# A change to a kernel

A Trainium2 kernel in Tile. Each change is traced through the code before it is run; then its result is given, and at the end why.

## The inputs

From the reference program:

~~~python
D_MODEL = 1024
BATCH = 1
SEQ = 512
DEPTH = 2
N_HEADS = 16
HEAD_DIM = D_MODEL // N_HEADS
D_FF = -(-8 * D_MODEL // (3 * 256)) * 256
N_A_LAYERS = DEPTH // 2
N_B_LAYERS = DEPTH - N_A_LAYERS
BLOCK = 128
ROPE_THETA = 10000.0
NORM_EPS = 1e-6
DILATED_BRANCHES = ((128, 1), (512, 4), (2048, 16))
DEPTH_2 = 1
HG_HEADS = 4
HG_KDIM = 128
HG_VDIM = 128
HG_KWIDTH = HG_HEADS * HG_KDIM
HG_WIDTH = HG_HEADS * HG_VDIM
DA_HEADS = 4
DA_HEAD_DIM = 64
DA_WIDTH = DA_HEADS * 2 * DA_HEAD_DIM
MIX_WIDTH = HG_WIDTH + DA_WIDTH
IN_SIZES = (HG_KWIDTH, HG_KWIDTH, HG_WIDTH, HG_WIDTH, DA_WIDTH, DA_WIDTH, DA_WIDTH)
IN_WIDTH = sum(IN_SIZES)
D_FF_2 = -(-8 * D_MODEL // (3 * 256)) * 256
CHUNK = 64
Q_BLOCK = 128
EPS = 1e-6
N_MOD = 6
_drawn_inputs = setup_inputs
def setup_inputs(seed=0):
    out = dict(first_inputs(seed))
    for name, value in second_inputs(seed + 1).items():
        if name != "x":
            out[name + "_2"] = value
    return out
def setup_inputs(seed=0):
    import zlib
    import numpy as np
    out = dict(_drawn_inputs(seed))
    spreads = {}
    factors = {'norm_mix': 3.272,
     'norm_kv': 8.0,
     'norm_ffn': 2.922,
     'norm_final': 2.708,
     'b_ada_2': 4.443,
     'norm1_w_2': 7.539,
     'hgrn_gnorm_w_2': 8.0,
     'diff_lambda_k1_2': 4.634,
     'diff_lambda_q2_2': 64.0,
     'diff_lambda_k2_2': 64.0,
     'diff_subln_w_2': 64.0,
     'norm2_w_2': 8.0,
     'final_norm_w_2': 7.678}
    for name, (base, spread) in spreads.items():
        noise = np.random.default_rng([zlib.crc32(name.encode()), seed]).standard_normal(out[name].shape)
        drawn = base * np.exp(spread * noise) if base else spread * noise
        out[name] = __import__('jax').numpy.asarray(drawn.astype(out[name].dtype))
    for name, factor in factors.items():
        out[name] = (out[name] * factor).astype(out[name].dtype)
    return out
~~~

## The kernel

This version passes the check below. Parts that the changes do not touch are left out, as marked.

~~~python
import math
from contextlib import ExitStack
import numpy as np
import concourse.bass as bass
import concourse.tile as tile
from concourse import mybir
from concourse._compat import with_exitstack
FT = mybir.dt.float32
FR = mybir.dt.float32r
U8 = mybir.dt.uint8
I32 = mybir.dt.int32
AF = mybir.ActivationFunctionType
OP = mybir.AluOpType
P = 128
T = 512
D = 1024
KT = 8
NTB = 4
FF = 2816
NF = FF // P
HALF = NF // 2
EPS = 1e-6
NEG = -(2.0 ** 100)
UNIT = 16
LATE = 2
ORDER_IN = (("f", 0), ("va", 0), ("a", 0), ("f", 1), ("vh", 0), ("a", 1), ("va", 1), ("a", 2), ("f", 2), ("a", 3), ("f", 3),
            ("vh", 1), ("g", 0), ("g", 1), ("g", 2), ("g", 3))
ORDER2 = (4, 5, 0, 1, 6, 2, 7, 3)
LAT = 0.2
RAWBUFS = 2
QKBUFS = 2
VZBUFS = 2
AHEAD = -0.2
POOLK = 2
SLACK = 5.0
FORCE = 3
WARM = 9
VEC = {}
_o = 0
for _n, _w in (("norm_mix0", 8), ("norm_mix1", 8), ("norm_kv", 8), ("norm_ffn0", 8), ("norm_ffn1", 8),
               ("norm_final", 8), ("norm1", 8), ("norm2", 8), ("final", 8), ("c", 8), ("b_ada", 48),
               ("gnorm", 1), ("subln", 1), ("lb", 8), ("lam", 256)):
    VEC[_n] = (_o, _w)
    _o += _w
NVEC = _o
CST = {"tri": 0, "nones": 1, "mask0": 2, "ident": 3}
def weight_plan():
    tiles = []
    gains = {}
    def gain(name, width, i0):
        for hu in range(i0 // 8, len(tiles) // 8):
            gains[hu] = (name, width)
    def form_a(name, m_list, nk=KT, k0=0, c0=0):
        for m in m_list:
            for k in range(nk):
                tiles.append((name, (k0 + k) * P, c0 + m * P))
    def form_b(name, c0):
        for k in range(KT):
            for j in range(4):
                tiles.append((name, k * P, c0 + j * P))
    def pair_k(name, ca, cb):
        wide_k((name, ca), (name, cb))
    def wide_k(*cols):
        for k in range(KT):
            for name, c in cols:
                tiles.append((name, k * P, c))
    def out_proj(name, order):
        for ks in (order[:KT - LATE], order[KT - LATE:]):
            for m in range(KT):
                for k in ks:
                    tiles.append((name, k * P, m * P))
    def ffn(g, u, d, wide=False):
        for half in range(2):
            for f in range(half * HALF, (half + 1) * HALF):
                if wide and f == 0:
                    wide_k((g, 0), (u, 0), (g, P))
                    continue
                if not wide or f != 1:
                    form_a(g, [f])
                form_a(u, [f])
            form_a(d, range(8), nk=HALF, k0=half * HALF)
    for p in range(8):
        if p:
            form_a("w_qkv_a", [p])
            form_a("w_qkv_a", [p], c0=D)
        else:
            pair_k("w_qkv_a", 0, D)
        form_a("w_qkv_a", [p], c0=2 * D)
    out_proj("w_o_a", range(KT))
    ffn("w_gate0", "w_up0", "w_down0")
    while len(tiles) % UNIT:
        tiles.append(None)
    for p in range(8):
        i = len(tiles)
        pair_k("w_kv", p * P, D + p * P)
        gain("norm_kv", 256, i)
        if p % 2 == 0:
            i = len(tiles)
            pair_k("w_q_b", p * P, (p + 1) * P)
            gain("norm_mix1", 256, i)
    out_proj("w_o_b", range(KT))
    ffn("w_gate1", "w_up1", "w_down1")
    for what, h in ORDER_IN:
        if (what, h) == ("f", 0):
            wide_k(("w_in_2", 512), ("w_in_2", 0), ("w_in_2", 2048))
        elif what == "f":
            form_a("w_in_2", [h], c0=512)
            form_a("w_in_2", [h], c0=0)
        elif what == "a":
# ... lines 110 to 120 left out
PLAN, GAINS = weight_plan()
NTILES = len(PLAN)
NUNITS = -(-NTILES // UNIT)
LNEXP = "natural_log_exp_and_others"
SILU = "silu_and_others"
SIGMOID = "sigmoid_and_others"
TABLES = {AF.Exp: LNEXP, AF.Ln: LNEXP, AF.Silu: SILU, AF.Sigmoid: SIGMOID}
class Pool:
    def __init__(self, core, pool):
        self.core, self.pool, self.rings = core, pool, {}
    def tile(self, shape, dtype, name, bufs=1, tag=None):
        t = self.pool.tile(shape, dtype, name=name, tag=tag or name, bufs=bufs)
        ring = self.rings.setdefault(tag or name, [])
        ring.append(t.tensor.name)
        if len(ring) > bufs:
            self.core.inherit(t.tensor.name, ring[-1 - bufs])
        return t
class Core:
    def __init__(self, nc):
        self.nc = nc
        self.pe_t = 0.0
        self.act_t = 0.0
        self.dve_t = 0.0
        self.pool_t = 0.0
        self.dma_t = 0.0
        self.flags = {}
        self.free = list(range(8))
        self.held = []
# ... lines 149 to 151 left out
    def _span(self, ap):
        w = ap.ap[0][0]
        lo = ap.offset % w
        hi = lo + 1 + sum(s * (n - 1) for s, n in tuple(ap.ap)[1:])
        name = ap.tensor.name
        if ap.space == bass.MemoryType.PSUM:
            lo, hi = lo // 512 * 512, -(-hi // 512) * 512
        return name, lo, hi
    def inherit(self, name, old):
        t = [max(w, r) for _, _, w, r, _, _ in self.spans.pop(old, [])]
        if t:
            self.spans[name] = [(0, 1 << 30, 0.0, max(t), None, None)]
    def _ready(self, eng, outs, ins):
        t = 0.0
        for aps, write in ((outs, True), (ins, False)):
            for ap in aps:
                name, lo, hi = self._span(ap)
                psum = ap.space == bass.MemoryType.PSUM
                for a, b, w, r, we, re in self.spans.get(name, ()):
                    if a < hi and lo < b:
                        if we != eng:
                            t = max(t, w)
                        if (write or psum) and re != eng:
                            t = max(t, r)
        return t
    def _done(self, eng, outs, ins, t):
        for aps, write in ((ins, False), (outs, True)):
            for ap in aps:
                name, lo, hi = self._span(ap)
                kept = [e for e in self.spans.get(name, ()) if not (lo <= e[0] and e[1] <= hi and (write or e[4] is None
                                                                     and e[3] < t))]
                if not write:
                    kept = [e for e in kept if not (e[0] == lo and e[1] == hi and e[4] is None and e[5] == eng)]
                kept.append((lo, hi, t, 0.0, eng, None) if write else (lo, hi, 0.0, t, None, eng))
                self.spans[name] = kept
    def _run(self, eng, cost, outs, ins):
        t = max(getattr(self, eng), self._ready(eng, outs, ins)) + cost
        setattr(self, eng, t)
        self._done(eng, outs, ins, t + LAT)
        return t + LAT
    def mm(self, out, lhsT, rhs, start, stop, n=512, group=True):
        self.nc.tensor.matmul(out, lhsT, rhs, start=start, stop=stop, skip_group_check=not group)
        n = max(n, 16)
        cost = max(n / 600.0, 0.213) if rhs.dtype == FT else max(n / 2400.0, 0.105)
        return self._run("pe_t", cost + 0.003, [out], [lhsT, rhs])
    def tr(self, out, in_, ident):
        self.nc.tensor.transpose(out, in_, ident)
        return self._run("pe_t", 0.108, [out], [in_])
    def act(self, out, in_, func, n=512, **kw):
        need = TABLES.get(func)
        if need and need != self.table:
            self.preload(need)
        self.nc.scalar.activation(out, in_, func, **kw)
        aps = [kw[k] for k in ("scale", "bias") if k in kw and not isinstance(kw[k], float)]
        outs = [out] + ([kw["accum_out"]] if "accum_out" in kw else [])
        src = 0.05 if in_.space == bass.MemoryType.PSUM else 0.095
        return self._run("act_t", n / 1200.0 + src + (0.09 if aps else 0.0) + 0.09 * (len(outs) - 1), outs, [in_] + aps)
    def preload(self, name):
        if self.table == name:
            return
        self.table = name
        if name != SIGMOID:
            self.nc.scalar.preload_act_table_set(name)
        self.act_t = max(self.act_t, self.pe_t) + 1.28
    def _dve(self, n, rate, outs, ins):
        return self._run("dve_t", n / rate + 0.065 if n > 16 else 0.2, outs, ins)
    def tt(self, out, a, b, op, n=512):
        self.nc.vector.tensor_tensor(out, a, b, op)
        return self._dve(n, 960.0, [out], [a, b])
    def ptt(self, out, a, b, op, n=512):
        self.nc.gpsimd.tensor_tensor(out, a, b, op)
        return self._run("pool_t", n / 480.0 + 0.1, [out], [a, b])
    def ts(self, out, a, s1, s2, op0, op1=None, n=512, fast=True):
        if op1 is None:
            self.nc.vector.tensor_scalar(out, a, s1, None, op0)
        else:
            self.nc.vector.tensor_scalar(out, a, s1, s2, op0, op1)
        aps = [x for x in (s1, s2) if x is not None and not isinstance(x, (int, float))]
        return self._dve(n + (125 if aps and n > 16 else 0), 1920.0 if fast else 960.0, [out], [a] + aps)
    def stt(self, out, a, s, b, op0, op1, n=512):
        self.nc.vector.scalar_tensor_tensor(out, a, s, b, op0, op1)
        return self._dve(n + (0 if isinstance(s, float) else 58), 960.0, [out],
                         [a, b] + ([] if isinstance(s, float) else [s]))
    def ttr(self, out, a, b, s, first, op0, op1, acc, n=512):
        self.nc.vector.tensor_tensor_reduce(out, a, b, s, first, op0, op1, acc)
        return self._dve(n, 960.0, [out, acc], [a, b])
    def where(self, out, mask, a, n=512):
        self.nc.vector.copy_predicated(out, mask, a)
        return self._dve(n, 960.0, [out], [a, mask, out])
    def recip(self, out, a):
        self.nc.vector.reciprocal(out, a)
        return self._dve(16, 960.0, [out], [a])
    def copy(self, out, a, n=512):
        self.nc.vector.tensor_copy(out, a)
        return self._dve(n, 960.0, [out], [a])
    def dma(self, out, a, kb, sbuf=False):
        self.nc.sync.dma_start(out, a)
        t = max(self.dma_t, self._ready("dma_t", [out], [a] if sbuf else []) + 1.4, self.pe_t + 1.4) + kb / 360.0
        self.dma_t = t
        self._done("dma_t", [out], [a] if sbuf else [], t + 1.6)
        return t + 1.6
    def now(self):
        return self.pe_t + LAT
    def there(self, *aps):
        t = self._ready("pe_t", (), aps)
        if t > self.pe_t:
            yield t
    def clear(self, *aps):
        t = self._ready("pe_t", aps, ())
        while t > self.pe_t:
            yield t
            t = self._ready("pe_t", aps, ())
    def set(self, flag, t=0.0):
        self.flags[flag] = t
    def get(self, *flags):
        for f in flags:
            if f not in self.flags:
                yield f
        t = max(self.flags[f] for f in flags)
        if t > self.pe_t:
            yield t
    def alloc(self, n=1):
        if len(self.free) < n:
            yield lambda: len(self.free) >= n
        got, self.free = self.free[:n], self.free[n:]
        t = max((max(e[2], e[3]) for b in got for e in self.spans.get(self.psum, ()) if e[0] <= b * 512 < e[1]),
                default=0.0)
        if t > self.pe_t:
            yield t
        return got
    def reserve(self, banks):
        self.held = [b for b in banks if b not in self.free]
        self.free = [b for b in self.free if b not in banks]
    def release(self, banks):
        self.free += [b for b in banks if b not in self.held]
        self.held = [b for b in self.held if b not in banks]
    def spawn(self, gen, prio=10):
        th = [prio, len(self.threads), gen, None, 0.0]
        self.threads.append(th)
    def run(self, main):
        self.spawn(main, 1000)
        live = self.threads
        while live:
            ready = []
            for th in live:
                c = th[3]
                if c is None or (c in self.flags if isinstance(c, str) else c()):
                    ready.append(th)
            assert ready, ([(th[0], th[3]) for th in live], self.free)
            now = [th for th in ready if th[4] <= self.pe_t]
            if now:
                th = min(now, key=lambda q: (q[0], q[1]))
            else:
                th = min(ready, key=lambda q: q[4])
                self.pe_t = th[4]
            th[3], th[4] = None, 0.0
            try:
                r = next(th[2])
            except StopIteration:
                live.remove(th)
                continue
            if isinstance(r, (int, float)):
                th[4] = r
            else:
                th[3] = r
@with_exitstack
def kernel_body(ctx: ExitStack, tc, wst, wada, xT, vec, cst, rope, bias1, alibi, hmask, out):
    nc = tc.nc
    E = Core(nc)
    ctx.enter_context(tc.manual_schedule())
    persist = ctx.enter_context(tc.tile_pool(name="persist", bufs=1))
    wpool = Pool(E, ctx.enter_context(tc.tile_pool(name="wpool", bufs=1)))
    tmp = Pool(E, ctx.enter_context(tc.tile_pool(name="tmp", bufs=1)))
    psum = ctx.enter_context(tc.tile_pool(name="psum", bufs=1, space=bass.MemoryType.PSUM))
    ps = psum.tile([P, 8, 512], FT, name="ps")
    E.psum = ps.tensor.name
    h = persist.tile([P, KT, T], FT, name="h")
    xh = persist.tile([P, KT, T], FR, name="xh")
    xl = persist.tile([P, KT, T], FR, name="xl")
    vt = persist.tile([P, NVEC], FT, name="vt")
    cr = persist.tile([P, 4, P], FR, name="cr")
    ones = persist.tile([P, 1], FT, name="ones")
    epst = persist.tile([P, 1], FT, name="eps")
    mod = persist.tile([P, 48], FT, name="mod")
    sc = persist.tile([P, KT], FT, name="sc")
    acc = persist.tile([P, T], FT, name="acc")
    acc2 = persist.tile([P, T], FT, name="acc2")
    rb = persist.tile([P, T], FT, name="rb")
    rc = persist.tile([P, 4, NTB], FT, name="rc")
    gv = persist.tile([P, 64], FT, name="gv")
    def V(name, k=0, n=1):
        o, _ = VEC[name]
        return vt[:, o + k:o + k + n]
    ident = cr[:, CST["ident"], :].bitcast(FT)
    def C(name):
        return cr[:, CST[name], :]
    raw, half_hi, half_lo, highs, lows = {}, {}, {}, {}, {}
    state = {"loaded": 0, "prepped": 0, "i": 0}
    NHALF = -(-NTILES // 8)
    def load_unit():
        u = state["loaded"]
        t = wpool.tile([P, UNIT * P], FT, name="wraw", bufs=RAWBUFS)
        n = min(UNIT, NTILES - u * UNIT) * P
        E.dma(t[:, 0:n], wst[u, :, 0:n], n / 2)
        raw[u] = t
        state["loaded"] += 1
    quiet, by_hand = [], {0, 1}
    def raise_(hu):
        out, a, w, v, op, args = highs[hu].pop(0)
        d = E.act(out, a, AF.Copy, n=w) if v is None else E.act(out, a, AF.Copy, scale=v, n=w)
        lows[hu].append((d, op, args, w))
    def lower(hu):
        _, op, args, w = lows[hu].pop(0)
        op(*args, n=w)
    def finish(hu):
        hs, ls = highs[hu], lows[hu]
        while hs or ls:
            if quiet:
                yield lambda: not quiet
                continue
            th = max(E.act_t - SLACK, E._ready("act_t", [hs[0][0]], [hs[0][1]])) if hs else 1e9
            tl = max(E.dve_t - SLACK, ls[0][0]) if ls else 1e9
            if min(th, tl) > E.pe_t:
                yield min(th, tl)
            elif th <= E.pe_t:
                raise_(hu)
            else:
                lower(hu)
        load_ahead()
    def flush(hu):
        if hu in by_hand:
            return
        while highs.get(hu):
            raise_(hu)
        while lows.get(hu):
            lower(hu)
    def load_ahead():
        while state["loaded"] < NUNITS:
            old = 2 * (state["loaded"] - RAWBUFS)
            if any(x >= state["prepped"] or highs[x] or lows[x] for x in range(max(old, 0), old + 2)):
                break
            load_unit()
    def prep_half(split=1):
        hu = state["prepped"]
        t0 = hu * 8
        u, b = divmod(hu, 2)
        n = min(8, NTILES - t0) * P
        src = raw[u][:, b * 1024:b * 1024 + n]
        hi = wpool.tile([P, 1024], FR, name="whi", bufs=3)
        lo = wpool.tile([P, 1024], FR, name="wlo", bufs=3)
        g = GAINS.get(hu)
        name, w = g or (None, n // split)
        todo, lows[hu] = [], []
        highs[hu] = todo
        for i in range(n // w):
            c = slice(i * w, (i + 1) * w)
            if g:
                v = V(name, PLAN[t0 + i * (w // P)][1] // P)
                todo.append((hi[:, c], src[:, c], w, v, E.stt,
                             (lo[:, c], src[:, c], v, hi[:, c].bitcast(FT), OP.mult, OP.subtract)))
            else:
                todo.append((hi[:, c], src[:, c], w, None, E.tt,
                             (lo[:, c], src[:, c], hi[:, c].bitcast(FT), OP.subtract)))
        E.spawn(finish(hu), 900)
        half_hi[hu], half_lo[hu] = hi, lo
        state["prepped"] += 1
    def wtile(i, n=1, look=2, top=NHALF - 1):
        hu = i // 8
        while state["prepped"] <= min(hu + look, top):
            if state["prepped"] // 2 not in raw:
                for x in range(state["prepped"]):
                    flush(x)
                load_ahead()
            prep_half()
        if highs[hu] or lows[hu]:
            flush(hu)
            load_ahead()
        if i % 8 >= FORCE:
            flush(hu + 1)
        o = (i % 8) * P
        return half_hi[hu][:, o:o + n * P], half_lo[hu][:, o:o + n * P]
    def take(n):
        i = state["i"]
        state["i"] += n
        return i
    def skip_to_unit():
        state["i"] = -(-state["i"] // UNIT) * UNIT
    HALVES = (slice(0, T // 2), slice(T // 2, T))
    FULL = slice(0, T)
    def xs(k):
        return xh[:, k, :], xl[:, k, :]
    def mm3(o, w, x, first, last, n=T):
        E.mm(o, w[0], x[0], first, False, n=n)
        E.mm(o, w[0], x[1], False, False, n=n)
        E.mm(o, w[1], x[0], False, last, n=n)
    def frees(flag):
        return lambda k: E.set(f"{flag}{k}", E.now())
# ... lines 449 to 490 left out
    def split_hi(k, gain=None):
        if gain is None:
            return E.act(xh[:, k, :], h[:, k, :], AF.Copy)
        return E.act(xh[:, k, :], h[:, k, :], AF.Copy, scale=V(gain, k))
    def split_lo(k, gain=None):
        if gain is None:
            return E.tt(xl[:, k, :], h[:, k, :], xh[:, k, :].bitcast(FT), OP.subtract)
        return E.stt(xl[:, k, :], h[:, k, :], V(gain, k), xh[:, k, :].bitcast(FT), OP.mult, OP.subtract)
    def square(a, k, gain=None, c=FULL):
        n = c.stop - c.start
        if k == 0 and a is not None:
            q = a[:, c]
        elif n == T:
            q = tmp.tile([P, T], FT, name="sq", bufs=2)
        else:
            q = tmp.tile([P, n], FT, name="sqh", bufs=4)
        if gain is None:
            return q, E.act(q, h[:, k, c], AF.Square, n=n)
        return q, E.act(q, h[:, k, c], AF.Square, scale=V(gain, k), n=n)
    SPLIT = {"L2": KT - 2, "Z": KT - 2}
# ... lines 511 to 571 left out
    ALL = tuple(range(NTB))
    BLOCKS = ((0, 1), (2, 3))
    def col_sums(src, bank, tbs=ALL, c0=0, first=True, s0=0):
        for tb in tbs:
            E.mm(ps[:, bank, c0 + tb:c0 + tb + 1], src[:, tb * P - s0:(tb + 1) * P - s0], ones, first, True, n=16,
                 group=False)
            first = False
    def newton(dst, y, m, n):
        t = tmp.tile([P, 2, n], FT, name="nw", bufs=4)
        E.stt(t[:, 0], y, -0.5, m, OP.mult, OP.mult, n=4)
        E.tt(t[:, 1], t[:, 0], y, OP.mult, n=4)
        return E.stt(dst, t[:, 1], 1.5, y, OP.add, OP.mult, n=4)
    def rsqrt_cols(dst, m, n=NTB):
        t = tmp.tile([P, 2, n], FT, name="rs", bufs=4)
        yield E.act(t[:, 0], m, AF.Ln, n=4)
        yield E.act(t[:, 1], t[:, 0], AF.Exp, scale=-0.5, n=4)
        yield newton(dst, t[:, 1], m, n)
    def rstd_bank(dst, bank, width, tbs=ALL):
        n = len(tbs)
        src = ps[:, bank, tbs[0]:tbs[0] + n]
        m = tmp.tile([P, n], FT, name="ms", bufs=4)
        t = tmp.tile([P, 2, n], FT, name="rs", bufs=4)
        d = E.act(t[:, 0], src, AF.Ln, scale=1.0 / width, bias=epst, n=4)
        E.ts(m, src, 1.0 / width, EPS, OP.mult, OP.add, n=4)
        yield d
        yield E.act(t[:, 1], t[:, 0], AF.Exp, scale=-0.5, n=4)
        yield newton(dst, t[:, 1], m, n)
    def rstd_cols(dst, src, bank, width, tbs=ALL):
        col_sums(src, bank, tbs)
        yield E.now()
        yield from rstd_bank(dst, bank, width, tbs)
    def bcast(src, bank, tbs=ALL):
        for i, tb in enumerate(tbs):
            E.tr(ps[:, bank, tb * P:(tb + 1) * P], src[:, i:i + 1].to_broadcast([P, P]), ident)
# ... lines 606 to 620 left out
    def preload(name=LNEXP):
        E.preload(name)
    KEYS = (((1, 0), (3, 384)), ((2, 0),), ((0, 0),))
    QRYS = (((2, 0), (0, 384)), ((1, 0),), ((3, 0),))
    GW = (512, 256, 512)
    KPOS = {j: (g, c0) for g, bl in enumerate(KEYS) for j, c0 in bl}
    ZB = ((0, 1), (2,), (3, 4))
    ROWS = (slice(0, 64), slice(64, 128))
    def zv(g, hd, c0, c1):
        if g == 1:
            return ps[:, 2, hd * 256 + c0:hd * 256 + c1]
        return ps[:, ZB[g][hd], c0:c1]
    def zview(g):
        if g == 1:
            return ps[:, 2, :].rearrange("p (hd n) -> p hd n", hd=2)
        return ps[:, ZB[g][0]:ZB[g][0] + 2, :]
    def make_pad(pool):
        t = pool.tile([P, 2, P], FR, name="pad")
        nc.gpsimd.memset(t.bitcast(FT), 0.0)
        return t
    def fill_pad(pad, rows):
        for hd in range(2):
            E.act(pad[ROWS[hd], hd, :], rows(hd), AF.Copy, n=P)
    PASSES = ((0, 0), (0, 1), (1, 0))
    def split_two(t, lo, src, scale=1.0):
        for hd in range(2):
            r = ROWS[hd]
            E.act(t[r, hd, :], src[r, :], AF.Copy, scale=scale)
        for hd in range(2):
            r = ROWS[hd]
            a, b = src[r, :], t[r, hd, :].bitcast(FT)
            yield E._ready("dve_t", (), (b,)) - AHEAD
            if src.space == bass.MemoryType.PSUM:
                E.stt(lo(hd), a, scale, b, OP.mult, OP.subtract)
            else:
                E.tt(lo(hd), a, b, OP.subtract)
    def stacked(pool, name, src, bufs=1, scale=1.0):
        t = pool.tile([P, 2, T], FR, name=name + "st", bufs=bufs)
        yield from split_two(t, lambda hd: t[ROWS[1 - hd], hd, :], src, scale)
        return t
    def doubled(pool, name, src, bufs=1, scale=1.0):
        t = pool.tile([P, 2, T], FR, name=name + "hh", bufs=bufs)
        lo = pool.tile([P, T], FR, name=name + "lo", bufs=bufs)
        yield from split_two(t, lambda hd: lo[ROWS[hd], :], src, scale)
        return t, lo
    def double(t):
        for hd in range(2):
            d = E.dma(t[ROWS[1 - hd], hd, :].bitcast(FT), t[ROWS[hd], hd, :].bitcast(FT), 128, sbuf=True)
        return d
    def place(t, src, other):
        for hd in range(2):
            d = E.dma(t[ROWS[hd ^ other], hd, :].bitcast(FT), src[ROWS[hd], :], 128, sbuf=True)
        return d
    def stacked_by_dma(pool, name, src, hi, bufs):
        t = pool.tile([P, 2, T], FR, name=name + "st", bufs=bufs)
        yield E.act(hi.bitcast(FR), src, AF.Copy)
        place(t, hi, 0)
        yield E.tt(src.bitcast(FR), src, hi, OP.subtract)
        return t, place(t, src, 1)
    def doubled_by_dma(pool, name, src, hi, bufs):
        t = pool.tile([P, 2, T], FR, name=name + "hh", bufs=bufs)
        lo = pool.tile([P, T], FR, name=name + "lo", bufs=bufs)
        yield E.act(hi.bitcast(FR), src, AF.Copy)
        place(t, hi, 0)
        d = place(t, hi, 1)
        E.tt(lo, src, hi, OP.subtract)
        return (t, lo), d
    def out_operand(tag, o, flags, xfree, order=tuple(range(KT))):
        def add_k(k):
            yield from E.get(*flags[k], f"{xfree}{k}")
            yield E.act(xh[:, k, :], o[:, k, :], AF.Copy)
            E.set(f"{tag}k{k}", E.tt(xl[:, k, :], o[:, k, :], xh[:, k, :].bitcast(FT), OP.subtract))
        for k in order:
            E.spawn(add_k(k), 5)
    def out_proj(tag, upd, order=tuple(range(KT)), scale=None, halves=None):
        def partial(m, b):
            yield E.now()
            if scale is None:
                E.tt(h[:, m, :], ps[:, b, :], h[:, m, :], OP.add)
            else:
                E.stt(h[:, m, :], ps[:, b, :], scale(m), h[:, m, :], OP.mult, OP.add)
            E.release([b])
        early, late = order[:KT - LATE], order[KT - LATE:]
        i = take(KT * KT)
        for m in range(KT):
# ... lines 706 to 718 left out
        for t, cols in enumerate(halves or (FULL,)):
            n = cols.stop - cols.start
            for m0 in range(0, KT, 4):
                banks = []
                top = (i + KT * LATE - 1) // 8 + 1 if halves and t == 0 else NHALF - 1
                for y, k in enumerate(late):
                    yield from E.get(f"{tag}k{k}")
                    for m in range(m0, m0 + 4):
                        if y == 0:
                            banks += yield from E.alloc()
                        mm3(ps[:, banks[m - m0], cols], wtile(i + m * LATE + y, top=top),
                            (xh[:, k, cols], xl[:, k, cols]), y == 0, k == late[-1], n)
                        if k == late[-1]:
# ... lines 732 to 735 left out
    def ffn(tag, pool, explicit, upd, split=False):
        ph = [pool.tile([P, T], FR, name=f"ph{i}") for i in range(HALF)]
        pl = [pool.tile([P, T], FR, name=f"pl{i}") for i in range(HALF)]
        def act_chain(half, f, bg, bu):
            if half:
                yield from E.get(f"{tag}d{f}")
            s = pool.tile([P, T], FT, name="fs", bufs=2)
# ... lines 743 to 745 left out
            else:
                yield from E.get(f"{tag}rb")
                g = pool.tile([P, T], FT, name="fg", bufs=2)
                u = pool.tile([P, T], FT, name="fu", bufs=2)
# ... lines 750 to 780 left out
            if last == KT:
                continue
            i = take((KT - last) * HALF)
            for t in range(2):
                for m in range(last, KT):
                    b = yield from E.alloc()
                    yield from gemm_a(b[0], i + (m - last) * HALF, lambda k: (ph[k], pl[k]), nk=HALF, cols=HALVES[t],
                                      top=NHALF - 1 if t else (i + (KT - last) * HALF - 1) // 8)
                    E.spawn(upd(m, b[0], half, t), 3)
    E.dma(vt[:, 0:KT], vec[:, 0:KT], 4)
    first = wpool.tile([P, UNIT * P], FT, name="wraw", bufs=RAWBUFS)
    for k in range(KT):
        E.dma(h[:, k, :], xT[:, k, :], 256)
        E.dma(first[:, 2 * k * P:2 * (k + 1) * P], wst[0, :, 2 * k * P:2 * (k + 1) * P], 128)
    nc.vector.memset(rb, 0.0)
    idle = rb.bitcast(mybir.dt.bfloat16)
    for _ in range(WARM):
        E.mm(ps[:, 7, :], idle[:, 0:P], idle[:, 0:T], True, True)
    raw[0] = first
    state["loaded"] = 1
    constants = rb.rearrange("p (a b) -> p a b", a=4)
    E.dma(constants, cst, 256)
    load_unit()
    E.dma(vt[:, KT:], vec[:, KT:], 200)
    nc.vector.memset(ones, 1.0)
    nc.vector.memset(epst, EPS)
    preload()
    def evac_v(tag, pool, p, bank, vz, keep=False):
        yield from E.get(f"{tag}0rb")
        f = pool.tile([P, T], FT, name="vT", bufs=2)
        d = E.tt(f, ps[:, bank, :], rb, OP.mult)
        E.release([] if keep else [bank])
        if keep:
            E.set("Az1_-1", d)
        yield d
        if p >= VZBUFS:
            yield from E.get(f"{tag}pv{p - VZBUFS}_0", f"{tag}pv{p - VZBUFS}_1")
        b = yield from E.alloc()
        for j in range(NTB):
            E.tr(ps[:, b[0], j * P:(j + 1) * P], f[:, j * P:(j + 1) * P], ident)
        yield E.now()
        t = vz[p] = pool.tile([P, NTB, 4, 64], FR, name="vz", bufs=VZBUFS)
        z = ps[:, b[0], :].rearrange("p (j hd e) -> p j hd e", j=NTB, hd=2)
        hi = t[:, :, 0:4:3, :]
        yield E.act(hi, z, AF.Copy)
        d = E.tt(t[:, :, 1:3, :], z, hi.bitcast(FT), OP.subtract)
        E.release(b)
        E.set(f"{tag}v{p}", d)
    def pv(tag, pool, p, w, vz, o, hd, own=True):
        def evac(bank):
            yield E.now()
            r, x = slice(hd * 64, hd * 64 + 64), slice(64 - hd * 64, 128 - hd * 64)
            yield E.act(o[r, p, :], ps[x, bank, :], AF.Copy)
            d = E.tt(o[r, p, :], ps[r, bank, :], o[r, p, :], OP.add)
            E.release([bank])
            E.set(f"{tag}o{p}_{hd}", d)
        e = f"_{hd}" if own else ""
        yield from E.get(f"{tag}w0_{p}{e}", f"{tag}v{p}")
        b = yield from E.alloc()
        for x, j in enumerate((1, 3, 2, 0)):
            g, c0 = KPOS[j]
            yield from E.get(f"{tag}w{g}_{p}{e}")
            n = T - P * j
            for y in range(2):
                E.mm(ps[:, b[0], j * P:], vz[p][:, j, 2 * hd:2 * hd + 2, :].rearrange("p x e -> p (x e)"),
                     w[g][y][:, 0 if own else hd, c0:c0 + n], not x and not y, True, n=n, group=False)
        E.set(f"{tag}pv{p}_{hd}", E.now())
        E.spawn(evac(b[0]), 4)
    def attention0(pool):
        o = pool.tile([P, KT, T], FT, name="o")
        vz, pad = {}, make_pad(pool)
        qk = {}
        def evac_qk(p, which, bank, scale, keep=False):
            yield from E.get("A0rb")
            f = pool.tile([P, T], FT, name="qkf", bufs=2)
            d = E.stt(f, ps[:, bank, :], scale, rb, OP.mult, OP.mult)
            E.release([] if keep else [bank])
            if keep:
                E.set("Az2_-1", d)
            yield d
            if p >= QKBUFS:
                yield from E.get(f"Aqk{p - QKBUFS}")
            if which == "k" or p:
                yield from E.get(f"Aq{p}" if which == "k" else f"Ak{p - 1}")
            hi = pool.tile([P, T], FT, name="hin")
            if which == "q":
                qk["q", p], d = yield from doubled_by_dma(pool, "q", f, hi, QKBUFS)
            else:
                qk["k", p], d = yield from stacked_by_dma(pool, "k", f, hi, QKBUFS)
                if p:
                    yield from E.get(f"Aqk{p - 1}")
                fill_pad(pad, lambda hd: hi[ROWS[hd], 2 * P:3 * P])
            E.set(f"A{which}{p}", d)
        def first_hook(k):
            for kk in range(3) if k == 0 else range(k + 2, min(k + 3, KT)):
                hu, left = kk // 4, 3 - kk % 4
                split_hi(kk, "norm_mix0")
                while len(highs[hu]) > left:
                    raise_(hu)
                E.set(f"A0x{kk}", split_lo(kk, "norm_mix0"))
                while len(lows[hu]) + len(highs[hu]) > left:
                    lower(hu)
            if k == KT - 1:
                by_hand.clear()
                E.act(cr, constants, AF.Copy)
            for kk in (k - 1, k)[k == 0:1 + (k == KT - 1)]:
                q, d = square(acc, kk)
                if kk:
                    d = E.tt(acc, acc, q, OP.add)
                E.set(f"A0a{kk}", d)
        def pair(p):
            last = p == 7
            e, sp, w = [None] * 3, [None] * 3, [None] * 3
            z = [zview(g) for g in range(3)]
            def chain(g):
                n = 2 * GW[g]
                if p:
                    yield from E.get(f"Ae{g}_{p - 1}")
                t = e[g] = pool.tile([P, 2, GW[g]], FT, name=f"e{g}")
                yield E.ts(t.bitcast(I32), z[g].bitcast(I32), 0x7FFFFFFF, None, OP.bitwise_and, n=n, fast=False)
                yield E.act(t, t, AF.Exp, scale=-1.0, n=n)
                yield E.act(t, t, AF.Ln, bias=1.0, n=n)
                yield E.stt(t, z[g], 0.0, t, OP.max, OP.add, n=n)
                if p:
                    yield from E.get(f"Asp{g}_{p - 1}")
                hi = pool.tile([P, 2, GW[g]], FR, name=f"sph{g}")
                lo = pool.tile([P, 2, GW[g]], FR, name=f"spl{g}")
                sp[g] = (hi, lo)
                yield E.act(hi, t, AF.Copy, n=n)
                E.set(f"As{g}_{p}", E.tt(lo, t, hi.bitcast(FT), OP.subtract, n=n))
            def weights(g):
                n = 2 * GW[g]
                yield E.now()
                d = E.act(e[g], z[g], AF.Exp, n=n)
                E.set(f"Az{g}_{p}", d)
                if last:
                    E.release(ZB[g])
                yield d
                if p:
                    yield from E.get(f"Apv{p - 1}_0", f"Apv{p - 1}_1")
                hi = pool.tile([P, 2, GW[g]], FR, name=("wh0", "wh1", "sph2")[g])
                lo = pool.tile([P, 2, GW[g]], FR, name=("wl0", "wl1", "spl2")[g])
                w[g] = (hi, lo)
                yield E.act(hi, e[g], AF.Copy, n=n)
                d = E.tt(lo, e[g], hi.bitcast(FT), OP.subtract, n=n)
                E.set(f"Ae{g}_{p}")
                E.set(f"Aw{g}_{p}", d)
            def suffix(j):
                g, c0 = KPOS[j]
                for hd in range(2 - (g == 1)):
                    for j2 in range(3, j - 1, -1):
                        g2, c2 = KPOS[j2]
                        n = T - P * j2
                        for i in range(2):
                            st = C("tri") if j2 == j else C("nones")
                            if g == 1:
                                E.mm(z[1][:, :, P * (j2 - j):], st, sp[g2][i][:, :, c2:c2 + n], False, True, n=2 * n,
                                     group=False)
                            else:
                                E.mm(zv(g, hd, c0 + P * (j2 - j), c0 + T - P * j), st, sp[g2][i][:, hd, c2:c2 + n],
                                     False, True, n=n, group=False)
            yield from E.get(f"Aq{p}", f"Ak{p}")
            (qh, ql), kk = qk["q", p], qk["k", p]
            for g, blocks in enumerate(KEYS):
                yield from E.get(f"Az{g}_{p - 1}")
                for low in range(2):
# ... lines 947 to 988 left out
        for p in range(8):
            if p == 0:
# ... lines 991 to 994 left out
                E.spawn(pair(p), 10 + p)
            for which, scale in (("q", 0.125), ("k", 1.0))[:2 * (p > 0)]:
                if p >= QKBUFS:
                    yield from E.get(f"Aqk{p - QKBUFS}")
                early = (p, which) == (1, "q")
                b = (3,) if early else (yield from E.alloc())
                yield from gemm_a(b[0], take(KT))
                E.spawn(evac_qk(p, which, b[0], scale, early), 4)
                if which == "k":
                    E.spawn(pair(p), 10 + p)
            if p >= 2:
# ... lines 1006 to 1010 left out
    def ada(pool):
        tiles = []
        def load():
            i = len(tiles)
            if i < 6 * KT:
                wt = pool.tile([P, D], FT, name="adaw", bufs=4)
                E.dma(wt, wada[i // KT, i % KT], 512)
                tiles.append(wt)
# ... lines 1019 to 1023 left out
        for j in range(6):
            a = pool.tile([P, D], FT, name="adacc")
            for k in range(KT):
# ... lines 1027 to 1031 left out
                load()
                yield max(E.pe_t + 4.0, d)
            hi = pool.tile([P, D], FR, name="adah")
            yield E.act(hi, a, AF.Copy, n=D)
            lo = pool.tile([P, D], FR, name="adal")
# ... lines 1037 to 1042 left out
            row = pool.tile([1, D], FT, name="adar", bufs=2)
# ... lines 1044 to 1046 left out
            r8 = pool.tile([KT, P], FT, name="ada8", bufs=2)
            yield E.dma(r8, row, 4, sbuf=True)
            b = yield from E.alloc()
            E.tr(ps[:, b[0], 0:KT], r8, ident[0:KT, 0:KT])
# ... lines 1051 to 1055 left out
    def softmax_rows(s, g, z, bias, mx, den, flag, heads=(0, 1)):
# ... lines 1057 to 1059 left out
        for i, c0 in QRYS[g]:
            n = P * (i + 1)
            for x, hd in enumerate(heads):
                d = E.ttr(s[:, x, c0:c0 + n], z(hd, c0, c0 + n), bias[:, T - n:], 1.0, 2 * NEG, OP.add,
                          OP.max, mx[:, c:c + 1], n=n)
                c += 1
            yield E.dve_t - AHEAD
        E.set(flag)
        cs = slice(x0, c)
        yield E.ts(mx[:, cs], mx[:, cs], -1.0, None, OP.mult, n=4)
        c = x0
        for i, c0 in QRYS[g]:
            n = P * (i + 1)
            for x in range(nh):
                a = s[:, x, c0:c0 + n]
                d = E.act(a, a, AF.Exp, bias=mx[:, c:c + 1], accum_out=den[:, c:c + 1], n=n)
                c += 1
            yield E.act_t - AHEAD
        yield d
        yield E.recip(den[:, cs], den[:, cs])
    def attention1(pool):
        o = pool.tile([P, KT, T], FT, name="o")
        vz, pad = {}, make_pad(pool)
        bias = pool.tile([P, T], FT, name="bias")
        rp = pool.tile([P, 2, T], FT, name="rp")
# ... lines 1085 to 1087 left out
        def evac_qk(p, which, bank, scale, x):
            yield from E.get("Brope")
            if x >= 2:
                yield from E.get(f"Bf{x - 2}")
            f = pool.tile([P, T], FT, name="rf", bufs=2)
            fs = pool.tile([P, T], FT, name="rfs", bufs=2)
            t1 = pool.tile([P, T], FT, name="rt", bufs=2)
            d = E.act(f, ps[:, bank, :], AF.Copy)
            for q4 in range(4):
                s4 = q4 ^ 1
                d = E.dma(fs[q4 * 32:(q4 + 1) * 32, :], f[s4 * 32:(s4 + 1) * 32, :], 64, sbuf=True)
            E.stt(t1, ps[:, bank, :], scale, rp[:, 0, :], OP.mult, OP.mult)
            E.release([bank])
            yield d
            yield E.stt(fs, fs, scale, rp[:, 1, :], OP.mult, OP.mult)
            yield E.tt(t1, t1, fs, OP.add)
            if p >= 2:
                yield from E.get(f"Bqk{p - 2}_0", f"Bqk{p - 2}_1")
            if which == "k":
                qk["k", p], d = yield from doubled_by_dma(pool, "k", t1, f, 2)
            else:
                qk["q", p], d = yield from stacked_by_dma(pool, "q", t1, f, 2)
                if p:
                    yield from E.get(f"Bqk{p - 1}_0", f"Bqk{p - 1}_1")
                fill_pad(pad, lambda hd: f[ROWS[hd], P:2 * P])
            E.set(f"Bf{x}")
            E.set(f"B{which}{p}", d)
        def rope_scale():
            yield from E.get("B0rb")
            for i in range(2):
                d = E.tt(rp[:, i, :], rp[:, i, :], rb, OP.mult)
            E.set("Brope", d)
        def head(p, hd):
            r = slice(hd * 64, hd * 64 + 64)
            md = pool.tile([P, 2, 4], FT, name=f"md{hd}", bufs=2)
            mx, den = md[:, 0, :], md[:, 1, :]
            s, w = [None] * 3, [None] * 3
            def rows(g):
                s[g] = pool.tile([P, 1, GW[g]], FT, name=f"s{g}{hd}")
# ... lines 1127 to 1138 left out
            def weights(g):
# ... lines 1140 to 1144 left out
                hi = pool.tile([P, 1, n], FR, name=f"wh{g}{hd}")
                lo = pool.tile([P, 1, n], FR, name=f"wl{g}{hd}")
# ... lines 1147 to 1186 left out
        def pair(p):
            for hd in range(2):
                E.spawn(head(p, hd), 10 + 2 * p + hd)
# ... lines 1190 to 1221 left out
    def explicit_x(bank, gain, shift, tag, t):
        c = HALVES[t]
        n = T // 2
        for k in range(KT):
            u = tmp.tile([P, n], FT, name="ut", bufs=3)
# ... lines 1227 to 1236 left out
    def mod_col(j):
        return lambda k: mod[:, j * 8 + k:j * 8 + k + 1]
    ga, gb = gv[:, 0:8], gv[:, 8:16]
    def modulation():
        yield from E.get("mod")
        for g, j, names in ((ga, 8, ("norm1", "norm_final")), (gb, 32, ("norm2",))):
            E.ts(g, mod[:, j:j + 8], 1.0, None, OP.add, n=8)
            for n in names:
                d = E.tt(g, g, V(n, 0, 8), OP.mult, n=8)
        E.set("mods", d)
    def norm_in(t):
# ... lines 1248 to 1259 left out
        m = tmp.tile([P, 2, 2], FT, name="mi", bufs=4)
        e = tmp.tile([P, 2], FT, name="me", bufs=4)
# ... lines 1262 to 1264 left out
        rr = tmp.tile([P, 2, 2], FT, name="ri", bufs=4)
        yield from rsqrt_cols(rr.rearrange("p a b -> p (a b)"), m.rearrange("p a b -> p (a b)"))
        bcast(rr[:, 1, :], b[1], tbs)
        E.tt(rc[:, 0, r], rr[:, 0, :], rr[:, 0, :], OP.max, n=4)
        yield E.now()
        yield from explicit_x(b[1], lambda k: ga[:, k:k + 1], mod_col(0), "L2", t)
        E.release(b)
        E.set(f"L2n{t}")
    def residual_in():
        yield from E.get("L2n0", "L2n1")
        b = yield from E.alloc()
        bcast(rc[:, 0], b[0])
        yield E.now()
        yield E.act(rb, ps[:, b[0], :], AF.Copy)
        E.release(b)
        for k in range(KT):
            E.stt(h[:, k, :], h[:, k, :], V("norm_final", k), rb, OP.mult, OP.mult)
            yield E.dve_t + 1.0
        E.set("L2h", E.dve_t)
    def norm_half(tag, t, bank):
        tbs = BLOCKS[t]
# ... lines 1286 to 1304 left out
        r = tmp.tile([P, 2], FT, name="rh", bufs=4)
# ... lines 1306 to 1310 left out
    def norm_mid(tag, t, gain, shift):
        b = []
        yield from norm_half(tag, t, b)
        yield from explicit_x(b[1], gain, shift, tag, t)
        if t:
            preload(SILU)
        E.release(b)
    def head_norm(pool, bank, width, gain, dst):
        yield E.now()
        q = pool.tile([P, T], FT, name="hsq", bufs=2)
        E.act(q, ps[:, bank, :], AF.Square)
        yield E.act(dst, ps[:, bank, :], AF.Copy)
        c = tmp.tile([P, NTB], FT, name="hc", bufs=4)
        yield from rstd_cols(c, q, bank, width)
        bcast(c, bank)
        yield E.now()
        yield E.stt(dst, dst, gain, ps[:, bank, :], OP.mult, OP.mult)
    def layer2(pool):
        o = pool.tile([P, KT, T], FT, name="o")
        vh = pool.tile([P, NTB, 512], FT, name="vh")
        va = pool.tile([P, NTB, 512], FT, name="va")
        hm = pool.tile([P, 7, P], U8, name="hm")
        hmf = pool.tile([P, 7, P], FT, name="hmf", tag="at", bufs=2)
# ... lines 1334 to 1336 left out
        def setup():
# ... lines 1338 to 1340 left out
            l0, l1 = V("lb", 0, 4), V("lb", 4, 4)
            E.tt(t[:, 0:4], l0, l1, OP.max, n=4)
            E.tt(t[:, 4:8], l0, t[:, 0:4], OP.subtract, n=4)
            E.tt(t[:, 8:12], l1, t[:, 0:4], OP.subtract, n=4)
            lp = pool.tile([P, T], FT, name="lp", tag="hsq", bufs=2)[:, 0:P].rearrange("p (a b) -> p a b", a=2)
# ... lines 1346 to 1357 left out
        def evac_f(hd, bank):
            yield from E.get("Csetup")
            if hd >= 2:
                yield from E.get(f"Chgo{hd - 2}")
            f = pool.tile([P, T], FT, name="hf", bufs=2)
            k = pool.tile([P, T], FT, name="hk", bufs=2)
            fq[hd] = [f, k]
            yield E.act(f, ps[:, bank, :], AF.Sigmoid)
            E.release([bank])
            yield E.ts(f, f, om[:, hd:hd + 1], lb[:, hd:hd + 1], OP.mult, OP.add)
            E.set(f"Cf{hd}", E.ts(k, f, -1.0, 1.0, OP.mult, OP.add))
        def evac_q(hd, bank):
            if hd >= 2:
                yield from E.get(f"Chgo{hd - 2}")
            q = pool.tile([P, T], FT, name="hq", bufs=2)
            fq["q", hd] = q
            E.set(f"Chq{hd}", E.act(q, ps[:, bank, :], AF.Copy))
            E.release([bank])
        def evac_a(hd, which, bank):
            if hd >= 1:
                yield from E.get(f"Cqk{hd - 1}")
            if which == "q":
                qk["q", hd] = yield from stacked(pool, "q", ps[:, bank, :], scale=0.125)
                d = E.dve_t + LAT
            else:
                qk["k", hd] = yield from doubled(pool, "k", ps[:, bank, :])
                d = double(qk["k", hd][0])
            E.release([bank])
            E.set(f"C{which}{hd}", d)
        def evac_g(hd, bank):
            yield from E.get(f"Chgo{hd}")
            sg = pool.tile([P, T], FT, name="sg", tag="hf", bufs=2)
            yield E.act(sg, ps[:, bank, :], AF.Silu)
            E.release([bank])
            E.set(f"Co{hd}", E.tt(o[:, hd, :], o[:, hd, :], sg, OP.mult))
# ... lines 1393 to 1405 left out
            def evac():
                yield E.now()
                for y in range(2):
                    d = E.act(dst[:, 2 * y:2 * y + 2, half * 256:half * 256 + 256],
                              ps[:, b[y], :].rearrange("p (a b) -> p a b", a=2), AF.Copy)
                    E.release([b[y]])
                    yield d
                E.set(f"{flag}{half}", d)
            E.spawn(evac(), 4)
        def one(evac, *args, **kw):
            b = yield from E.alloc()
            yield from gemm_a(b[0], take(KT), **kw)
            E.spawn(evac(*args, b[0]), 4)
        def hgrn(heads):
            for hd in heads:
# ... lines 1421 to 1423 left out
                at = pool.tile([P, 10, P], FT, name="at", bufs=2)
                a4 = at[:, 0:4, :]
                def blocks(b):
                    for t4 in range(4):
                        c = slice(t4 * P, (t4 + 1) * P)
                        E.mm(ps[:, b, c], k[:, c], q[:, c], True, True, n=P)
# ... lines 1430 to 1480 left out
                E.release(b)
                E.set(f"Chgo{hd}", E.dve_t)
        AB = (0, 2, 0)
        TB = (0, 2, 1)
        biases = []
        def load_bias(hd):
            biases.append(pool.tile([P, T], FT, name="al", bufs=2))
            E.dma(biases[-1], alibi[hd], 256)
        def attn():
            yield lambda: not E.held
            load_bias(0)
            for hd in range(4):
# ... lines 1493 to 1496 left out
                avh = pool.tile([P, NTB, P], FR, name="avh")
                avl = pool.tile([P, NTB, P], FR, name="avl")
# ... lines 1499 to 1503 left out
                mx = pool.tile([P, 8], FT, name="mx")
                den = pool.tile([P, 8], FT, name="den")
                s, w = [None] * 3, [None] * 3
                def rows(g):
                    s[g] = pool.tile([P, 2, GW[g]], FT, name=f"s{g}")
# ... lines 1509 to 1522 left out
                def weights(g):
                    n = GW[g]
                    yield E.now()
                    z = ps[:, TB[g], 0:n]
                    hi = pool.tile([P, n], FR, name=f"wh{g}")
                    lo = pool.tile([P, n], FR, name=f"wl{g}")
                    w[g] = (hi, lo)
                    yield E.act(hi, z, AF.Copy, n=n)
                    E.set(f"Cw{g}_{hd}", E.tt(lo, z, hi.bitcast(FT), OP.subtract, n=n))
# ... lines 1532 to 1562 left out
                yield from head_norm(pool, 3, P, sub, o[:, 4 + hd, :])
                E.set(f"Co{4 + hd}", E.dve_t)
            E.release(range(4))
        E.spawn(setup(), 8)
# ... lines 1567 to 1591 left out
    def scaled(t):
        c = HALVES[t]
        for k in range(KT):
            if k < KT - 1:
                yield from E.get(f"Za{k}" + (f"_{t}" if k > SPLIT["Z"] - 1 else ""))
            else:
                yield from E.get(f"Zq_{t}")
            yield E.act_t - SLACK
            d = E.act(h[:, k, c], h[:, k, c], AF.Copy, scale=V("final", k), n=T // 2)
            E.set(f"Zs{k}_{t}", d)
    def final(t):
        c = HALVES[t]
        b = []
        E.spawn(scaled(t), 3)
        yield from norm_half("Z", t, b)
        for k in range(KT):
            yield from E.get(f"Zs{k}_{t}")
            d = E.tt(h[:, k, c], ps[:, b[1], c], h[:, k, c], OP.mult, n=T // 2)
            if k % 2:
                E.dma(out[:, k - 1:k + 1, c], h[:, k - 1:k + 1, c], 256, sbuf=True)
            yield d
    def down(nxt, **kw):
        def upd(m, b, half, t=None):
            return update(m, b, nxt if half else None, scale=kw.get("scale"), x=kw.get("x", True),
                          gain2=kw.get("gain2"), t=t)
        return upd
    def main():
        with tc.tile_pool(name="attn0", bufs=1) as pool:
            pool = Pool(E, pool)
            yield from attention0(pool)
        with tc.tile_pool(name="ffn0", bufs=1) as pool:
# ... lines 1623 to 1629 left out
        with tc.tile_pool(name="attn1", bufs=1) as pool:
            pool = Pool(E, pool)
            yield from attention1(pool)
        with tc.tile_pool(name="ffn1", bufs=1) as pool:
# ... lines 1634 to 1639 left out
        with tc.tile_pool(name="layer2", bufs=1) as pool:
# ... lines 1641 to 1644 left out
        with tc.tile_pool(name="ffn2", bufs=1) as pool:
# ... lines 1646 to 1650 left out
def _cols(a):
    return np.ascontiguousarray(a.reshape(-1, P).T)
# ... lines 1653 to 1702 left out
_ORDER = ("wst", "wada", "xT", "vec", "cst", "rope", "bias1", "alibi", "hmask")
def kernel(**inputs):
# ... lines 1705 to 1708 left out
    args = [nc.dram_tensor(n, arrays[n].shape, mybir.dt.from_np(arrays[n].dtype), kind="ExternalInput").ap()
            for n in _ORDER]
    out = nc.dram_tensor("out", (P, KT, T), FT, kind="ExternalOutput").ap()
# ... lines 1712 to 1717 left out
~~~

## The check

Each version is built for the chip and then run in the instruction-level simulator with its race detector on. The run must end, and the outputs must be finite and agree with the reference within bounds. A version can fail by a data race, a semaphore race, a deadlock, NaN or inf, wrong values, a read of memory that it has not written, or a refusal by the build. The simulator fills memory that was never written with NaN and refuses most reads of bytes that still belong to an earlier tile. Tile gives a tile its slot at its first write; tiles of one tag take their slots in the order in which the code first writes them, while other ready work may be reordered; a deadlock over slots is found when the kernel is built.

## Change 1, to the kernel above

~~~diff
--- before.py
+++ after.py
@@ -22,7 +22,7 @@
 EPS = 1e-6
 NEG = -(2.0 ** 100)
 UNIT = 16
-LATE = 2
+LATE = 3
 ORDER_IN = (("f", 0), ("va", 0), ("a", 0), ("f", 1), ("vh", 0), ("a", 1), ("va", 1), ("a", 2), ("f", 2), ("a", 3), ("f", 3),
             ("vh", 1), ("g", 0), ("g", 1), ("g", 2), ("g", 3))
 ORDER2 = (4, 5, 0, 1, 6, 2, 7, 3)
~~~

### Trace

1. The diff has one hunk: `LATE = 2` becomes `LATE = 3`. It is read in `weight_plan`'s `out_proj` (`order[:KT - LATE]`, `order[KT - LATE:]`) and in the kernel's `out_proj` (`early, late`, the index `i + m * LATE + y`, and `top = (i + KT * LATE - 1) // 8 + 1`). It touches the order of weight tiles in `wst`, the ring tags `wraw`, `whi`, `wlo`, and the PSUM banks of the late part. No shape changes.

2. Does the weight order still match the indices? The plan emits, for the early slice, m = 0..7 with 5 values of k: 40 tiles. Then the late slice gives m = 0..7 with 3 values: 24 tiles. The total stays 64 = `KT * KT`, so `take(KT * KT)` and every later offset stay put. The late index `i + m * LATE + y` runs from base to base + 23, and matches the m-major plan provided that `i` at that point is the start of the late part, original i + 40. The early lines (706 to 718) are left out. With LATE = 2 the base had to be i0 + 48. The printed late expression `(i + KT * LATE - 1) // 8 + 1` counts KT * LATE tiles from `i`, so `i` has been advanced there; whether by `KT * len(early)` or by a literal is unseen.

3. Alignment of halves: with LATE = 2 the late part is 16 tiles, two halves. With 3 it is 24, three halves. The starts are i0 + 48 against i0 + 40, both multiples of 8 past i0. For layer 0, i0 = 8 * 24 = 192, so the late part starts at 232, half 29, and ends at 255, half 31. For layer 1 the plan is padded to a unit and also starts on a half boundary: 8 pairs of 16 plus 4 of 16 is 192.

4. How does the late loop walk the tiles? For `m0 = 0`: y = 0 visits m = 0..3 at offsets 0, 3, 6, 9; y = 1 visits 1, 4, 7, 10; y = 2 visits 2, 5, 8, 11. Formerly the offsets for `m0 = 0` were 0, 2, 4, 6 and 1, 3, 5, 7, all in one half. Now offset 9 lies in half H + 1, and y = 1 returns to half H. For `m0 = 4`: offsets 12, 15, 18, 21, then 13, 16, 19, 22, then 14, 17, 20, 23: halves H + 1 and H + 2, alternating.

5. Does the return to an older half meet a recycled slot? `whi` and `wlo` have `bufs=3`. `wtile` prepares while `prepped <= min(hu + look, top)` with `look=2`, so a read in half hu brings in hu + 2 at most. At offset 9, hu = H + 1, so half H + 3 is prepared: `prep_half` calls `wpool.tile(... name="whi", bufs=3)`, a fourth tile on a ring of three. H + 3 takes the slot of H. The next read, y = 1 with m = 0, uses `half_hi[H]` again.

6. Is the write of H + 3 issued before that read? `prep_half` only queues `highs` and spawns `finish(hu)` at priority 900. But `if i % 8 >= FORCE: flush(hu + 1)` forces only hu + 1. At offset 9, i % 8 = 1, so there is no flush of H + 2. At y = 1 the code runs `wtile` at offsets 1, 4, 7: offset 4 flushes H + 1, already done. Before that read, H + 3 can be written only by `finish`, which runs when the late generator yields and ACT has slack.

7. Does the generator yield between? Each y does `yield from E.get(f"{tag}k{k}")`, which yields whenever the flag is absent or its time lies past `pe_t`; waiting for late k is this part's purpose. Also y = 0 calls `E.alloc()`, perhaps yielding. During such a yield `finish(H + 3)` may emit `raise_`: its ready time is `E._ready("act_t", ...)`, and `inherit` makes it the last modelled read of H, in the past. Priority 900 precedes main's 1000. So the write of H + 3 can be emitted, then H is read.

8. Does a later site force it? For `m0 = 4`, y = 0: offset 18 is half H + 2, preparing H + 4 into H + 1's slot; offset 21 (i % 8 = 5) calls `flush(H + 3)`, not H + 4. Then y = 1 reads 13, in H + 1, after possible yields. Offsets 14, 13, 15 call `flush(H + 2)` harmlessly. With `halves`, `top` caps at H + 3 for t = 0, still four halves, and for t = 1 H is revisited from offset 0 after H + 3 exists.

9. What follows from reading H after H + 3's first write? Tile hands the slot over at that write once the old tile's accesses are released; H's release depends on all its accessors, including the later matmuls on PE. The ACT write then waits for PE matmuls that stand later in code. Those matmuls, in PE order, must not depend on that ACT stream. With `manual_schedule` the code order is kept: ACT's blocked write stands before ACT's later splits (`xh` for later k), which the matmuls with y = 2 before H's last read (offset 7 at y = 1, offset 5 at y = 2) need. That closes a cycle over slots, found at build.

10. Forecast: the ring of three is one short for a walk that spans three halves and comes back. The likeliest first meeting is a slot deadlock; a read of bytes handed to a newer tile ranks second. The hidden early lines are a smaller doubt.

Verdict before the run: it deadlocks (chance of passing: 14 in 100).

### Result

The version deadlocked.

~~~text
DeadlockException: Deadlock detected!
Tile whi_7283 (needed by I-7290, InstActivation from kernel.py::204) is waiting for a slot of tag 'whi' (without tag= or offset=, a tile's tag is its name) of pool 'wpool' (bufs=3); all of that tag's slots are held by whi_7078, whi_7185, whi_7248.
Tile wraw_7359 (needed by I-7360, InstDMACopy from kernel.py::248) is waiting for a slot of tag 'wraw' (without tag= or offset=, a tile's tag is its name) of pool 'wpool' (bufs=2); all of that tag's slots are held by wraw_7119, wraw_7269.
If the tiles on a line above must be live at the same time, raise bufs= for their tag or give some of them another tag.
  line 1712, in kernel: with tile.TileContext(nc) as tc:
~~~

## Trying a fix

Step 9 found it: `whi_7283` cannot get a slot while `whi_7078`, `whi_7185` and `whi_7248` hold the three; `wraw_7359` waits behind `wraw_7119` and `wraw_7269`. A repair must lay late weights out in walking order and let the first of `halves` stop within three halves.

~~~diff
--- before.py
+++ after.py
@@ -66,7 +66,10 @@
                 tiles.append((name, k * P, c))
     def out_proj(name, order):
-        for ks in (order[:KT - LATE], order[KT - LATE:]):
-            for m in range(KT):
-                for k in ks:
+        for m in range(KT):
+            for k in order[:KT - LATE]:
+                tiles.append((name, k * P, m * P))
+        for m0 in range(0, KT, 4):
+            for k in order[KT - LATE:]:
+                for m in range(m0, m0 + 4):
                     tiles.append((name, k * P, m * P))
     def ffn(g, u, d, wide=False):
@@ -721,5 +724,5 @@
             for m0 in range(0, KT, 4):
                 banks = []
-                top = (i + KT * LATE - 1) // 8 + 1 if halves and t == 0 else NHALF - 1
+                top = (i + KT * LATE - 1) // 8 if halves and t == 0 else NHALF - 1
                 for y, k in enumerate(late):
                     yield from E.get(f"{tag}k{k}")
@@ -727,5 +730,5 @@
                         if y == 0:
                             banks += yield from E.alloc()
-                        mm3(ps[:, banks[m - m0], cols], wtile(i + m * LATE + y, top=top),
+                        mm3(ps[:, banks[m - m0], cols], wtile(i + m0 * LATE + 4 * y + m - m0, top=top),
                             (xh[:, k, cols], xl[:, k, cols]), y == 0, k == late[-1], n)
                         if k == late[-1]:
~~~

The late index now climbs from 0 to 23, so half H + 3 is prepared only after the last read of H. With `halves`, the first pass stops at H + 2, and all three halves stay for the second. The plan and the index change together, with 64 tiles as before. The risks are left-out lines that may assume the old plan or a fixed late count, and four banks held through one more wait. Chance of passing: 82 in 100.

The patched version passed the check.

The run confirms, in the simulator and not on a chip, that the three hunks together cure the slot cycle with `LATE = 3` kept. None was tested alone, so the need for the `top` hunk rests on the code. That a repair must lay the weights out anew is not shown either: four buffers for `whi` and `wlo`, the kind of repair that the message suggests, would by the printed walk hold H to H + 3, but that was not tried, nor was the room for it in memory. It gives up look-ahead: in the first pass of `halves`, nothing past the late part's last half is prepared. The printed plan puts the late part of the first two layers on a half boundary; that it does so in the third, and that `i` has been advanced to it, rest on left-out lines.

## Why change 1 failed

The rule that decides the case comes from the message and the code: a tag has only `bufs` live tiles, and the first write of a new tile waits for the last read of the tile whose slot it takes. That wait cannot end when the read itself needs work that is queued behind the write. The message shows the wait for the slot; which queued work closes the cycle is inferred from the code. With `LATE = 2` each group of four m read eight tiles, one half, and went back only within it. The first pass of `halves` stopped at H + 2, so the second found all three halves in their slots.

On a chip. The build stops while the instructions are being ordered, so no program exists and nothing reaches a chip.

The trace in hindsight. Steps 4, 5, 6 and 9 decided it: the walk returns to an older half, the ring is three, and the write stands on an ordered queue.

Step 8's case with `halves` holds too: under the change `top` is (i + 23) // 8 + 1 = H + 3, so t = 1 reads H again after H + 3 has been prepared. There the write of H + 3 needs no yield to come first, because `flush(H + 3)` at offset 21 of the first pass issues whatever is left of it. The patched version drops the + 1 for that reason.

Step 2 rested on left-out lines. The patched version passes with the late part still taken from i0 + 40, which speaks for an `i` advanced by the length of the early part. Which layer deadlocked, and whether a yield or a `flush` let the write out, stay open.

To carry over. When a change alters which tiles of a ring a loop visits, or in what order, list them in visiting order and compare the span from the oldest one still to be read to the newest one prepared with the ring's `bufs`. Where the span is larger, check whether the remaining reads need anything queued behind the newest tile's first write.
